# A change to a kernel

A Trainium2 kernel in raw Bass. Each change is traced through the code before it is run; then its result is given, and at the end why.

## The inputs

From the reference program:

~~~python
D_MODEL = 1024
BATCH = 1
SEQ = 256
DEPTH = 2
GRID_W = 64
CTX_LEN = 256
N_EVEN = (DEPTH + 1) // 2
N_ODD = DEPTH // 2
N_MOD = 9
D_FF = 2816
D_POOL = D_MODEL // 4
POOL_WINDOWS = (2, 4, 8, 16)
N_POOL_GROUPS = len(POOL_WINDOWS)
POOL_GROUP_DIM = D_POOL // N_POOL_GROUPS
D_HGRN = D_MODEL - D_POOL
HGRN_HEAD_DIM = 128
N_HGRN_HEADS = D_HGRN // HGRN_HEAD_DIM
HGRN_CHUNK = 64
D_IN_AB = D_POOL + 5 * D_HGRN
D_GMLP = D_MODEL
GMLP_CHUNK = 128
GMLP_GROUP_DIM = 128
N_GMLP_GROUPS = D_GMLP // GMLP_GROUP_DIM
EPS = 1e-6
kernel_name = 'hybrid_pool_hgrn2_gmlp_macaron_dit'
_drawn_inputs = setup_inputs
def setup_inputs(seed: int = 0) -> dict:
    key = jax.random.key(seed)
    ks = jax.random.split(key, 23)
    D = D_MODEL
    def nrm(k, shape, scale):
        return jax.random.normal(k, shape, jnp.float32) * scale
    return {
        'x': nrm(ks[0], (BATCH, SEQ, D), 1.0),
        'c': nrm(ks[1], (BATCH, D), 1.0),
        'ctx': nrm(ks[2], (BATCH, CTX_LEN, D), 1.0),
        'c_ctx': nrm(ks[3], (D,), 1.0),
        'mod_w': nrm(ks[4], (DEPTH, D, N_MOD * D), 0.5 * D ** -0.5),
        'mod_b': nrm(ks[5], (DEPTH, N_MOD * D), 0.02),
        'norm_g': 1.0 + nrm(ks[6], (DEPTH, 3, D), 0.05),
        'ffn_w1': nrm(ks[7], (DEPTH, 2, D, D_FF), D ** -0.5),
        'ffn_w3': nrm(ks[8], (DEPTH, 2, D, D_FF), D ** -0.5),
        'ffn_w2': nrm(ks[9], (DEPTH, 2, D_FF, D), D_FF ** -0.5),
        'ab_w_in': nrm(ks[10], (N_EVEN, D, D_IN_AB), D ** -0.5),
        'pool_w': nrm(ks[11], (N_EVEN, N_POOL_GROUPS, POOL_GROUP_DIM, POOL_GROUP_DIM), POOL_GROUP_DIM ** -0.5),
        'pool_scale': 1.0 + nrm(ks[12], (N_EVEN, D_POOL), 0.05),
        'hgrn_lb': nrm(ks[13], (N_EVEN + 1, 2, D_HGRN), 1.0),
        'hgrn_norm_g': 1.0 + nrm(ks[14], (N_EVEN, D_HGRN), 0.05),
        'ab_w_out': nrm(ks[15], (N_EVEN, D_POOL + D_HGRN, D), (D_POOL + D_HGRN) ** -0.5),
        'gmlp_w_in': nrm(ks[16], (N_ODD, D, 2 * D_GMLP), D ** -0.5),
        'gmlp_ln_g': 1.0 + nrm(ks[17], (N_ODD, D_GMLP), 0.05),
        'gmlp_ln_b': nrm(ks[18], (N_ODD, D_GMLP), 0.02),
        'gmlp_w_s': nrm(ks[19], (N_ODD, N_GMLP_GROUPS, GMLP_CHUNK, GMLP_CHUNK), GMLP_CHUNK ** -0.5),
        'gmlp_b_s': 1.0 + nrm(ks[20], (N_ODD, N_GMLP_GROUPS, GMLP_CHUNK), 0.05),
        'gmlp_w_out': nrm(ks[21], (N_ODD, D_GMLP, D), D_GMLP ** -0.5),
        'final_g': 1.0 + nrm(ks[22], (D,), 0.05),
    }
def setup_inputs(seed=0):
    import zlib
    import numpy as np
    out = dict(_drawn_inputs(seed))
    spreads = {}
    factors = {'ctx': 7.239,
     'c_ctx': 7.534,
     'pool_scale': 8.0,
     'hgrn_lb': 4.617,
     'hgrn_norm_g': 6.335,
     'gmlp_ln_g': 5.536,
     'gmlp_ln_b': 34.142,
     'gmlp_b_s': 5.619}
    for name, (base, spread) in spreads.items():
        noise = np.random.default_rng([zlib.crc32(name.encode()), seed]).standard_normal(out[name].shape)
        drawn = base * np.exp(spread * noise) if base else spread * noise
        out[name] = jnp.asarray(drawn.astype(out[name].dtype))
    for name, factor in factors.items():
        out[name] = (out[name] * factor).astype(out[name].dtype)
    return out
~~~

## The kernel

This version passes the check below. Parts that the changes do not touch are left out, as marked.

~~~python
from contextlib import ExitStack
import numpy as np
import concourse.bass as bass
from concourse import mybir
F32 = mybir.dt.float32
F32R = mybir.dt.float32r
U8 = mybir.dt.uint8
ALU = mybir.AluOpType
ACT = mybir.ActivationFunctionType
AX = mybir.AxisListType
P = 128
D = 1024
KC = D // P
LAT = 256
CTX = 256
BOTH = LAT + CTX
FF = 2816
NF = FF // P
NF_FIRST = 12
POOL_TILES = 2
HEADS = 6
DH = 128
GRID_W = 64
PAD = 8
ROWS = LAT // GRID_W
RW = GRID_W + 2 * PAD
N_MOD = 9
GROUPS = 8
EPS = 1e-6
LEVELS = 8
SLOTS = 4
FIRST_PAIRS = KC
C_NORM, C_LB, C_HG, C_PS, C_C, C_CC, N_PAR = 0, 48, 72, 78, 80, 88, 96
class Step:
    def __init__(self, kind, layer, pA, pB, pEnd):
        self.kind, self.layer, self.pA, self.pB, self.pEnd = kind, layer, pA, pB, pEnd
def plan():
    steps, p, q = [], FIRST_PAIRS, 0
    def ffn(layer, j, T, f0, nf):
        nonlocal p, q
        s = Step("ffn", layer, p, p + nf, p + nf + nf // 2)
        s.j, s.T, s.f0, s.nf, s.q0 = j, T, f0, nf, q
        p += nf + nf // 2
        q += nf
        steps.append(s)
    def mix(kind, layer, n_in, n_out):
        nonlocal p
        steps.append(Step(kind, layer, p, p + n_in, p + n_in + n_out))
        p += n_in + n_out
# ... lines 50 to 57 left out
STEPS, N_PAIRS = plan()
JOBS = [(0, v, m) for m in (2, 3, 4) for v in (0, 1)] + [(0, 0, m) for m in range(5, 9)] \
    + [(1, 0, m) for m in range(9)]
JOBS_AT = {0: ((6, (0, 1)), (12, (2, 3))), 1: ((8, (6, 7)),), 3: ((8, (10, 11)),), 4: ((12, (14, 15)),), 6: ()}
JOBS_BEFORE = {0: (), 1: (4, 5), 2: (8, 9), 3: (), 4: (12, 13), 5: (16, 17), 6: (18,)}
def build(nc, t):
    stack = ExitStack()
    with stack:
        _build(nc, t, stack)
def _build(nc, t, stack):
    def sb(name, shape, dt=F32, within=stack):
        return within.enter_context(nc.sbuf_tensor(name, shape, dt))
# ... lines 70 to 73 left out
    w_hi = sb("w_hi", [P, SLOTS, D], F32R)
# ... lines 75 to 122 left out
    py = sb("py", [P, POOL_TILES, LAT], within=part)
# ... lines 124 to 149 left out
    ps = stack.enter_context(nc.psum_tensor("ps", [P, 8, 512], F32))
    sem = {name: stack.enter_context(nc.semaphore(name)) for name in (
# ... lines 152 to 162 left out
    def tok(T):
        return slice(0, T)
    def y_at(T, d):
        if T == BOTH:
            return ps[:, 4 + d if d < 4 else d - 4, :]
        return ps[:, 4 + d // 2, LAT * (d % 2):LAT * (d % 2) + LAT]
    def square_at(d, T):
        i = d % 6
        return (sq, act_s, hm)[i // 2][:, i % 2, tok(T)]
    def first_out(m):
        return ps[0:2, 1:3, :] if m == 0 else ps[0:2, 6:8, :]
    def out_rows(n):
        return ps[:, 2 * n:2 * n + 2, :].rearrange("p a b -> p (a b)")
    def ssq_bank(T):
        return 4 if T == BOTH else 0
    def mod_cols(layer, ctx, m):
        row = 2 if layer else ctx
        return mods[:, row, m * KC:(m + 1) * KC]
    def h_at(buf, T, f):
        return buf[:, f * T:(f + 1) * T] if isinstance(f, int) else buf[:, bass.ds(f * T, T)]
    def ap3(buf, width, offset, *dims):
        return bass.AP(buf, offset, [[width, P], *[list(d) for d in dims]])
    def picked_k(par_, B, lat_only, ctx_only=False):
        n, off = (LAT if lat_only or ctx_only else BOTH), par_ * 2 * BOTH + (LAT if ctx_only else 0)
        return ap3(Kd, 4 * BOTH, off, (2 * B, n // (2 * B)), (BOTH + B, 2), (1, B))
    def picked_q(par_, B):
        return ap3(Qd, 4 * LAT, par_ * 2 * LAT, (2 * B, LAT // (2 * B)), (LAT + B, 2), (1, B))
    def blocks(B):
        return (Fg, 2 * BOTH, 0) if B == 1 else (Fb, 2 * BOTH, block_at(B))
    def block_at(B):
        at, b = 0, 2
        while b < B:
            at += 2 * BOTH // b
            b *= 2
        return at
    def other_k(B, ctx_only=False):
        buf, width, at = blocks(B)
        n = BOTH // B
        pairs, skip = (CTX // (2 * B), LAT // B) if ctx_only else (n // 2, 0)
        return ap3(buf, width, at + skip + 1, (2, pairs), (n - 1, 2), (0, B))
    def other_q(B):
        buf, width, at = blocks(B)
        n = BOTH // B
        return ap3(buf, width, at + n + 1, (2, LAT // B // 2), (-n - 1, 2), (0, B))
    def as3(ap, B):
        return ap.rearrange("p (n two b) -> p n two b", two=2, b=B)
    def in_pairs(e, p0, n, body):
        done = 0
        if n >= 4:
            with e.Fori(0, n // 2) as i:
                body(i * 2, p0 % 2)
                body(i * 2 + 1, (p0 + 1) % 2)
            done = n // 2 * 2
        for l in range(done, n):
            body(l, (p0 + l) % 2)
    def with_jobs(e, si, first, body, take):
        s, at = STEPS[si], first
        for until, jobs in JOBS_AT[si] + ((s.nf, ()),):
            part_ = lambda l, parity, off=at: body(l + off, parity)
            in_pairs(e, s.pA + at, until - at, part_)
            take(jobs)
            at = until
    block = stack.enter_context(nc.Block())
    @block.sync
    def _(sp):
# ... lines 228 to 231 left out
        sp.dma_start(xin[:, 2:4, :], t["ctx"].rearrange("(n p) d -> p n d", p=P)).then_inc(sem["xin_full"], 16)
        def load(n, slot, src, free=True):
            if free:
                sp.wait_ge(sem["lo_done"], n - (SLOTS - 1))
            dst = w_raw[:, slot, :]
            if len(src.shape) == 3:
                dst = dst.rearrange("p (k c) -> p k c", k=KC)
            sp.dma_start(dst, src).then_inc(raw_full[slot], 16)
        def cols(w, c):
            v = w.rearrange("(k p) c -> p k c", p=P)
            return v[:, :, c * P:(c + 1) * P] if isinstance(c, int) else v[:, :, bass.ds(c * P, P)]
        def rows(w, r):
            return w[r * P:(r + 1) * P, :] if isinstance(r, int) else w[bass.ds(r * P, P), :]
# ... lines 245 to 252 left out
        for s in STEPS:
            if s.kind == "ffn":
                w1, w3, w2 = t["w1"][s.layer, s.j], t["w3"][s.layer, s.j], t["w2"][s.layer, s.j]
                def up(l, parity):
                    for j, w in enumerate((w1, w3)):
                        load(2 * (s.pA + l) + j, 2 * parity + j, cols(w, l + s.f0))
                def down(l, parity):
                    for j in range(2):
                        load(2 * (s.pB + l) + j, 2 * parity + j, rows(w2, l * 2 + (s.f0 + j)))
                in_pairs(sp, s.pA, s.nf, up)
                if s.pEnd == N_PAIRS:
                    sp.wait_ge(sem["tile_used"], 2 * s.pA + SLOTS)
                    sp.dma_start(g_out[:, :], t["final_g"][None, :].to_broadcast((P, D))).then_inc(sem["g_out_in"], 16)
                in_pairs(sp, s.pB, s.nf // 2, down)
# ... lines 267 to 281 left out
            else:
                def columns(l, parity, off=0):
                    for j in range(2):
                        c = l * 2 + (j + KC) if off == 0 else l * 2 + j
                        load(2 * (s.pA + off + l) + j, 2 * parity + j, cols(t["gmlp_w_in"], c))
                for l in range(2):
                    columns(l, (s.pA + l) % 2)
                sp.wait_ge(sem["tile_used"], 2 * s.pA + SLOTS)
                sp.dma_start(ws[:, :, :], t["gmlp_w_s"].rearrange("g p q -> p g q")).then_inc(sem["gm_in"], 16)
                for dst, src in ((ln_g, t["gmlp_ln_g"]), (ln_b, t["gmlp_ln_b"]), (bs, t["gmlp_b_s"])):
# ... lines 292 to 302 left out
    def _(pool):
        pool.wait_ge(sem["act_setup"], 1)
        for n in range(SLOTS):
            pool.wait_ge(sem["hi_done"], n + 1)
            nc.gpsimd.tensor_tensor(w_lo[:, n, :], w_raw[:, n, :], w_hi[:, n, :].bitcast(F32), ALU.subtract).then_inc(sem["lo_done"], 1)
        pool.wait_ge(sem["tile_used"], 2 * FIRST_PAIRS + SLOTS)
        pool.sem_inc(sem["pool_held"], 1)
        def load(w, col, kk):
            src = w.rearrange("(k p) c -> p k c", p=P)[:, 2 * kk:2 * kk + 2]
            src = src[:, :, col] if isinstance(col, slice) else src[:, :, bass.ds(col, D)]
            pool.dma_start(m_raw[:, kk % 2, :, :], src).then_inc(m_full[kk % 2], 16)
# ... lines 314 to 341 left out
            def two(i, j):
                if len(vecs) == 2:
                    for v in vecs:
                        job(w, (i + m0) * D, v, j + v, (j0 + v) % 2)
                else:
                    for r in range(2):
                        job(w, (i * 2 + (m0 + r)) * D, vecs[0], j + r, (j0 + r) % 2)
# ... lines 349 to 358 left out
        def split(pair):
            for j in range(2):
                slot = 2 * ((s.pA + pair) % 2) + j
                pool.wait_ge(sem["hi_done"], 2 * (s.pA + pair) + j + 1)
                nc.gpsimd.tensor_tensor(w_lo[:, slot, :], w_raw[:, slot, :], w_hi[:, slot, :].bitcast(F32),
                                        ALU.subtract).then_inc(sem["lo_done"], 1)
        for pair in (1, 2, 3):
# ... lines 366 to 381 left out
    def _(act):
        def split(n, slot):
            act.wait_ge(raw_full[slot], raw_count(n, slot))
            act.wait_ge(sem["tile_used"], n + 1)
            nc.scalar.activation(w_hi[:, slot, :], w_raw[:, slot, :], ACT.Copy).then_inc(sem["hi_done"], 1)
        def split_next(l, p0, parity):
            for j in range(2):
                split((l + (p0 + 1)) * 2 + j, 2 * (1 - parity) + j)
        def publish(u, dst, bias=None):
            act.wait_ge(sem["t_done"], u + 1)
            if bias is None:
                nc.scalar.activation(dst, tbuf[:, u % 3, :], ACT.Copy).then_inc(sem["xhi_done"], 1)
            else:
                nc.scalar.activation(dst, tbuf[:, u % 3, :], ACT.Identity, bias=bias).then_inc(sem["xhi_done"], 1)
        def norm_rms(nrm, ev, T, beside=lambda d: None):
            nc.scalar.activation(stat[:, 6:7], eps[:, 0:1], ACT.Sqrt)
            for d in range(KC):
                act.wait_ge(sem["x_upd"], 8 * ev + d + 1)
                if d >= 6:
                    act.wait_ge(sem["sq_used"], SQ_MMS * nrm + d - 5)
                nc.scalar.activation(square_at(d, T), xT[:, d, tok(T)], ACT.Square).then_inc(sem["sq_done"], 1)
                beside(d)
            act.wait_ge(sem["sq_used"], SQ_MMS * (nrm + 1))
            nc.scalar.activation(rms[:, tok(T)], ps[:, ssq_bank(T), tok(T)], ACT.Sqrt, bias=eps[:, 0:1],
                                 scale=1.0 / D).then_inc(sem["rms_done"], 1)
        def norm(nrm, ev, T, shifts, u0, between=None):
            if nrm:
                norm_rms(nrm, ev, T)
            if between:
                between()
            for u, (k, c) in enumerate(norm_units(T)):
                publish(u0 + u, xn_hi[:, k, c * LAT:(c + 1) * LAT], shifts[c][:, k:k + 1])
# ... lines 414 to 421 left out
        for l in range(1, FIRST_PAIRS):
            split_next(l, 0, l % 2)
        act.wait_ge(sem["tile_used"], 2 * FIRST_PAIRS + SLOTS)
        nc.scalar.activation(mod_row[:, D:2 * D].rearrange("p (a b) -> p a b", a=2), first_out(1), ACT.Copy).then_inc(sem["row_copied"], 1)
        for si, s in enumerate(STEPS):
            if s.kind == "ffn":
                if not (si == 1):
                    norm(NRM[si], EV_BEFORE[si], s.T, shift_of(mod_cols, s.layer, 6 * s.j, s.T),
                         U0[si])
                def up(l, parity):
                    split_next(l, s.pA, parity)
                    act.wait_ge(sem["tile_used"], (l + s.pA) * 2 + 1 + SLOTS)
                    act.wait_ge(sem["gated"], l + (s.q0 + 1))
                    nc.scalar.activation(act_s[:, parity, tok(s.T)], ps[:, 2 * parity, tok(s.T)],
                                         ACT.Silu).then_inc(sem["silu_done"], 1)
                    act.wait_ge(sem["gated"], l + (s.q0 + 3))
                    nc.scalar.activation(h_at(h_hi, s.T, l), hm[:, parity, tok(s.T)],
                                         ACT.Copy).then_inc(sem["hhi_done"], 1)
# ... lines 440 to 445 left out
            elif s.kind == "ab":
                def split_pair(pair):
                    for j in range(2):
                        split(2 * (s.pA + pair) + j, 2 * ((s.pA + pair) % 2) + j)
                norm(NRM[si], EV_BEFORE[si], BOTH, shift_of(mod_cols, 0, 3, BOTH), U0[si], lambda: split_pair(1))
                def bank(pair, j):
                    return ps[:, 2 * ((s.pA + pair) % 2) + j, :]
                def projected(pair, j):
                    act.wait_ge(sem["tile_used"], 2 * (s.pA + pair) + SLOTS + 1 + j)
                def gathers(h, levels):
                    for L in levels:
                        B = 1 << (L - 1)
# ... lines 458 to 461 left out
                        else:
                            act.wait_ge(sem["k_upd"], 7 * h + L - 1)
                        nc.scalar.activation(as3(Kc[:, L, :], B), picked_k(h % 2, B, True), ACT.Copy).then_inc(sem["gathered"], 1)
                        if L == 1:
                            act.wait_ge(sem["q_init"], h + 1)
# ... lines 467 to 469 left out
                def forget_sigmoid(h, j):
                    if j == 0 and h >= 1:
                        act.wait_ge(sem["f_done"], 2 * h)
                    projected(1 + 2 * h, j)
                    nc.scalar.activation(act_s[:, j, :], bank(1 + 2 * h, j), ACT.Sigmoid).then_inc(sem["sig_done"], 1)
                def gate_sigmoid(g, j):
                    projected(13 + g, j)
                    if g == 0:
                        act.wait_ge(sem[("q_init", "vt_done")[j]], HEADS)
                    else:
                        act.wait_ge(sem["g_done"], 2 * g - 1 + j)
                    nc.scalar.activation(hm[:, j, 0:LAT], bank(13 + g, j)[:, 0:LAT], ACT.Sigmoid).then_inc(sem["g_sig"], 1)
                def outputs(h):
                    act.wait_ge(sem["o_done"], h + 1)
                    nc.scalar.activation(osq, ps[:, 6, 0:LAT], ACT.Square)
                    nc.scalar.activation(Os[:, h, :], ps[:, 6, 0:LAT], ACT.Copy).then_inc(sem["o_copied"], 1)
                def output_rms(h):
                    act.wait_ge(sem["oss_done"], h + 1)
                    if h >= 1:
                        act.wait_ge(sem["o_scaled"], h)
                    nc.scalar.activation(orms, ps[:, 7, 0:LAT], ACT.Sqrt, bias=eps[:, 0:1], scale=1.0 / DH).then_inc(sem["orms_done"], 1)
# ... lines 491 to 530 left out
                for c in range(KC):
                    publish(U0[si] + 16 + c, mix_hi[:, c, :])
                    if c == 3:
                        gate_sigmoid(2, 0)
# ... lines 535 to 540 left out
            else:
                norm(NRM[si], EV_BEFORE[si], LAT, shift_of(mod_cols, 1, 3, LAT), U0[si])
                act.wait_ge(sem["ws_t"], 1)
                nc.scalar.activation(wsT[:, :, :], ps[:, 5:7, :].rearrange("p a (g q) -> p (a g) q", q=P), ACT.Copy).then_inc(sem["wsT_done"], 1)
                def gelu(l, j):
                    act.wait_ge(sem["tile_used"], 2 * (s.pA + l) + (j + 1 + SLOTS))
                    if l < 4:
                        if l:
                            act.wait_ge(sem["vt_done"], HEADS + 2 * (l - 1) + j + 1)
                        dst, done = hm[:, j, 0:LAT], sem["v_gelu"]
                    else:
                        dst, done = Ug[:, 2 * (l - 4) + j, :], sem["u_done"]
                    nc.scalar.activation(dst, ps[:, 2 * ((s.pA + l) % 2) + j, 0:LAT], ACT.Gelu_apprx_tanh).then_inc(done, 1)
                def ln_squares(n):
                    act.wait_ge(sem["ln_d"], n + 1)
                    nc.scalar.activation(ps[:, 4:6, :].rearrange("p a b -> p (a b)"), Vt[:, n, :], ACT.Square,
                                         bias=stat[:, 2 + n:3 + n], accum_out=stat[:, 4 + n:5 + n]).then_inc(sem["ln_a"], 1)
# ... lines 558 to 567 left out
                for g in range(GROUPS):
                    publish(U0[si] + 8 + g, xn_hi[:, g, 0:LAT])
                    if g in OUT_SPLITS:
                        l = OUT_SPLITS.index(g)
# ... lines 572 to 581 left out
    def _(dve):
        chain = [0]
        def link(ins):
            chain[0] += 1
            ins.then_inc(sem["dve_chain"], 1)
            dve.wait_ge(sem["dve_chain"], chain[0])
        def split(n, slot):
            dve.wait_ge(sem["hi_done"], n + 1)
            nc.vector.tensor_tensor(w_lo[:, slot, :], w_raw[:, slot, :], w_hi[:, slot, :].bitcast(F32),
                                    ALU.subtract).then_inc(sem["lo_done"], 1)
        def split_next(l, p0, parity):
            for j in range(2):
                split((l + (p0 + 1)) * 2 + j, 2 * (1 - parity) + j)
        def slot_read(u):
            if u >= 3:
                dve.wait_ge(sem["xn_done"], u - 2)
        def publish(u, dst_hi, dst_lo, bias=None):
            dve.wait_ge(sem["xhi_done"], u + 1)
            hi = dst_hi.bitcast(F32)
            if bias is None:
                ins = nc.vector.tensor_tensor(dst_lo, tbuf[:, u % 3, :], hi, ALU.subtract)
            else:
                ins = nc.vector.scalar_tensor_tensor(out=dst_lo, in0=tbuf[:, u % 3, :], scalar=bias, in1=hi,
                                                     op0=ALU.add, op1=ALU.subtract)
            ins.then_inc(sem["xn_done"], 1)
        def norm_sums(nrm, T):
            for d in range(SQ_MMS, KC):
                dve.wait_ge(sem["sq_done"], 8 * nrm + d + 1)
                total = square_at(SQ_MMS - 1, T)
                nc.vector.tensor_tensor(total, total, square_at(d, T), ALU.add).then_inc(sem["sq_sum"], 1)
                if d < KC - 1:
                    dve.wait_ge(sem["sq_sum"], (KC - SQ_MMS) * nrm + d - SQ_MMS + 1)
        def norm_rstd(nrm, T, half=None):
            x = tok(T) if half is None else slice(half * LAT, (half + 1) * LAT)
            dve.wait_ge(sem["rms_done"], nrm + 1)
            ins = nc.vector.reciprocal(rstd[:, x], rms[:, x])
            if half != 0:
                ins.then_inc(sem["rstd_done"], 1)
                dve.wait_ge(sem["rstd_done"], nrm + 1)
# ... lines 621 to 625 left out
            def scaled(u):
                k, c = units[u]
                slot_read(u0 + u)
                nc.vector.scalar_tensor_tensor(out=tbuf[:, (u0 + u) % 3, :], in0=xT[:, k, c * LAT:(c + 1) * LAT],
                                               scalar=scales[c][:, k:k + 1], in1=rstd[:, c * LAT:(c + 1) * LAT],
                                               op0=ALU.mult, op1=ALU.mult).then_inc(sem["t_done"], 1)
# ... lines 632 to 650 left out
        def take_jobs(jobs):
            if jobs:
                dve.wait_ge(sem["mod_red"], jobs[-1] + 3)
            for j in jobs:
                layer, vec, m = JOBS[j]
                finish_mod(2 if layer else vec, m, ps[:, 7, (j % 2) * KC:(j % 2 + 1) * KC]).then_inc(sem["mod_fin"], 1)
                dve.wait_ge(sem["mod_fin"], j + 2)
        def evict(ev, T, tiles, gates):
            per_bank = BOTH // T
            for d in range(KC):
                if d == KC - per_bank:
                    dve.wait_ge(sem["tile_used"], tiles + SLOTS)
                elif d % per_bank == 0:
                    dve.wait_ge(sem["y_ready"], Y0[ev] + d // per_bank + 1)
# ... lines 665 to 672 left out
        link(nc.vector.memset(eps[:, :], EPS))
        for s_, n_ in ((sem["tile_used"], SLOTS), (sem["gated"], 2), (sem["mod_red"], 2), (sem["acc_done"], 1)):
            dve.sem_inc(s_, n_)
        dve.wait_ge(sem["turned_in"], 1)
# ... lines 677 to 696 left out
        norm_rstd(0, BOTH, 0)
        dve.wait_ge(sem["lo_done"], SLOTS)
        for l in range(1, FIRST_PAIRS - 1):
            split_next(l, 0, l % 2)
# ... lines 701 to 705 left out
        split(2 * FIRST_PAIRS, 0)
        dve.wait_ge(sem["tile_used"], 2 * FIRST_PAIRS + SLOTS)
        nc.vector.tensor_copy(mod_row[:, 0:D].rearrange("p (a b) -> p a b", a=2), first_out(0)).then_inc(sem["row_copied"], 1)
        split(2 * FIRST_PAIRS + 1, 1)
# ... lines 710 to 718 left out
        for si, s in enumerate(STEPS):
            if s.kind == "ffn":
                m0 = 0 if s.j == 0 else 6
                if si != 1:
                    norm(NRM[si], s.T, shift_of(mod_cols, s.layer, m0 + 1, s.T), shift_of(mod_cols, s.layer, m0, s.T), U0[si])
                take_jobs(JOBS_BEFORE[si])
                def up(l, parity):
                    split_next(l, s.pA, parity)
                    dve.wait_ge(sem["silu_done"], l + (s.q0 + 1))
                    dve.wait_ge(sem["tile_used"], (l + s.pA) * 2 + 2 + SLOTS)
                    dve.wait_ge(sem["lo_done"], (l + s.pA) * 2 + 2)
                    nc.vector.tensor_tensor(hm[:, parity, tok(s.T)], act_s[:, parity, tok(s.T)], ps[:, 2 * parity + 1, tok(s.T)],
                                            ALU.mult).then_inc(sem["gated"], 1)
                    dve.wait_ge(sem["hhi_done"], l + (s.q0 + 1))
                    nc.vector.tensor_tensor(h_at(h_lo, s.T, l), hm[:, parity, tok(s.T)], h_at(h_hi, s.T, l).bitcast(F32),
                                            ALU.subtract).then_inc(sem["hlo_done"], 1)
# ... lines 735 to 738 left out
            elif s.kind == "ab":
                norm(NRM[si], BOTH, shift_of(mod_cols, 0, 4, BOTH), shift_of(mod_cols, 0, 3, BOTH), U0[si])
                take_jobs(JOBS_BEFORE[si])
                nc.vector.memset(xp[:, :, :], 0.0)
                nc.vector.memset(pw[:, :, :], 0.0).then_inc(sem["pool_w"], 1)
                def bank(pair, j):
                    return ps[:, 2 * ((s.pA + pair) % 2) + j, :]
# ... lines 746 to 759 left out
                def updates(h):
# ... lines 761 to 763 left out
                    for L in range(1, LEVELS):
                        B = 1 << (L - 1)
# ... lines 766 to 777 left out
                    dve.wait_ge(sem["k_upd"], 7 * h + 7)
                    k = picked_k(hp, P, False, True)
                    nc.vector.tensor_tensor(k, k, other_k(P, True), ALU.mult).then_inc(sem["k_final"], 1)
                def forget(h, j):
                    hp, c = h % 2, j * HEADS + h
                    dve.wait_ge(sem["sig_done"], 2 * h + j + 1)
                    if h >= 1:
                        dve.wait_ge(sem["q_upd"], 7 * h)
                    link(nc.vector.tensor_scalar(Fg[:, j, :], act_s[:, j, :], one_lb[:, c:c + 1], lb[:, c:c + 1],
                                                 ALU.mult, ALU.add))
                    if j == 0 and h >= 2:
                        dve.wait_ge(sem["kt_done"], h - 1)
                    nc.vector.tensor_scalar(Kd[:, hp, j, :], Fg[:, j, :], -1.0, 1.0, ALU.mult, ALU.add).then_inc(sem["f_done"], 1)
                def gate(g, j):
                    dve.wait_ge(sem["g_sig"], HEADS + 2 * g + j + 1)
                    nc.vector.tensor_tensor(Gs[:, 2 * g + j, :], bank(13 + g, j)[:, 0:LAT], hm[:, j, 0:LAT], ALU.mult).then_inc(sem["g_done"], 1)
# ... lines 794 to 813 left out
                def scaled_output(h):
                    dve.wait_ge(sem["orms_done"], h + 1)
                    link(nc.vector.reciprocal(orstd, orms))
                    dve.wait_ge(sem["o_copied"], h + 1)
                    nc.vector.scalar_tensor_tensor(out=Os[:, h, :], in0=Os[:, h, :], scalar=par[:, C_HG + h:C_HG + h + 1],
                                                   in1=orstd, op0=ALU.mult, op1=ALU.mult).then_inc(sem["o_scaled"], 1)
                dve.wait_ge(sem["tile_used"], 2 * s.pA + SLOTS + 1)
                dve.wait_ge(sem["pool_w"], 1)
                nc.vector.tensor_copy(rows_of(xp, 0), bank(0, 0)[:, 0:LAT].rearrange("p (r c) -> p r c", r=ROWS)).then_inc(sem["pool_in"], 1)
# ... lines 823 to 845 left out
                gate(1, 1)
                u0 = U0[si] + 16
                def mixed(c):
                    slot_read(u0 + c)
                    if c < POOL_TILES:
                        ins = nc.vector.tensor_scalar(tbuf[:, (u0 + c) % 3, :], py[:, c, :], par[:, C_PS + c:C_PS + c + 1], None, ALU.mult)
                    else:
                        if c % 2 == 0:
                            dve.wait_ge(sem["g_done"], c)
                        dve.wait_ge(sem["o_scaled"], c - 1)
                        ins = nc.vector.tensor_tensor(tbuf[:, (u0 + c) % 3, :], Os[:, c - 2, :], Gs[:, c - 2, :], ALU.mult)
                    ins.then_inc(sem["t_done"], 1)
# ... lines 858 to 874 left out
            else:
                norm(NRM[si], LAT, [mod_cols(1, 0, 4)], [mod_cols(1, 0, 3)], U0[si])
                take_jobs(JOBS_BEFORE[si])
                def turned(l):
                    for j in range(2):
                        dve.wait_ge(sem["vt_done"], HEADS + 2 * l + j + 1)
                        g = 2 * l + j
                        nc.vector.tensor_copy(Vt[:, :, g * P:(g + 1) * P],
                                              ps[:, 2 * ((s.pA + l) % 2) + j, 0:LAT].rearrange("p (a b) -> p a b", a=2)).then_inc(sem["v_copied"], 1)
                def mean(n):
                    link(nc.vector.tensor_reduce(stat[:, n:n + 1], Vt[:, n, :], AX.X, ALU.add))
                    nc.vector.tensor_scalar(stat[:, 2 + n:3 + n], stat[:, n:n + 1], -1.0 / D, None, ALU.mult).then_inc(sem["ln_d"], 1)
                def centred(n):
                    dve.wait_ge(sem["ln_a"], n + 1)
                    dve.wait_ge(sem["ln_d"], n + 1)
                    nc.vector.scalar_tensor_tensor(out=Vt[:, n, :], in0=Vt[:, n, :], scalar=stat[:, 2 + n:3 + n], in1=ln_g[:, :],
                                                   op0=ALU.add, op1=ALU.mult).then_inc(sem["ln_c"], 1)
                def normalised(n):
                    dve.wait_ge(sem["ln_c"], n + 1)
                    nc.vector.scalar_tensor_tensor(out=Vt[:, n, :], in0=Vt[:, n, :], scalar=stat[:, 4 + n:5 + n], in1=ln_b[:, :],
                                                   op0=ALU.mult, op1=ALU.add).then_inc(sem["ln_done"], 1)
                for l in range(8):
# ... lines 897 to 906 left out
                    if l == 6:
# ... lines 908 to 911 left out
                        normalised(1)
                u0 = U0[si] + 8
                def gated(g):
                    dve.wait_ge(sem["sv_done"], g + 1)
                    slot_read(u0 + g)
                    bias = ap3(bs, D, g * P, (0, 2), (1, P))
                    link(nc.vector.tensor_tensor(sv[:, g % 2, :].rearrange("p (a b) -> p a b", a=2),
                                                 ps[:, g % 4, 0:LAT].rearrange("p (a b) -> p a b", a=2), bias, ALU.add))
                    nc.vector.tensor_tensor(tbuf[:, (u0 + g) % 3, :], sv[:, g % 2, :], Ug[:, g, :], ALU.mult).then_inc(sem["t_done"], 1)
                dve.wait_ge(sem["tile_used"], 2 * s.pB + SLOTS)
                gated(0)
                for g in range(GROUPS):
# ... lines 924 to 928 left out
                        split_next(l, s.pB, (s.pB + l) % 2)
                split_next(3, s.pB, (s.pB + 3) % 2)
                evict(EV[si], LAT, 2 * s.pEnd, [mod_cols(1, 0, 5)])
        dve.wait_ge(sem["g_out_in"], 16)
        for n in range(2):
            dve.wait_ge(sem["out_rms"], n + 1)
            link(nc.vector.reciprocal(stat[:, 2 + n:3 + n], stat[:, n:n + 1]))
            nc.vector.scalar_tensor_tensor(out=yo[:, n, :], in0=out_rows(n), scalar=stat[:, 2 + n:3 + n], in1=g_out[:, :],
                                           op0=ALU.mult, op1=ALU.mult).then_inc(sem["yo_done"], 1)
    @block.tensor
    def _(pe):
        def product(out, st_hi, st_lo, mv_hi, mv_lo, start, stop, shared=False):
            nc.tensor.matmul(out, st_lo, mv_hi, start=start, stop=False, skip_group_check=shared)
            nc.tensor.matmul(out, st_hi, mv_lo, start=False, stop=False, skip_group_check=shared)
            return nc.tensor.matmul(out, st_hi, mv_hi, start=False, stop=stop, skip_group_check=shared)
        def tile_ready(n):
            pe.wait_ge(sem["lo_done"], n + 1)
        def project(n, slot, T):
            tile_ready(n)
            for k in range(KC):
                w = slice(k * P, (k + 1) * P)
                last = product(ps[:, slot, 0:T], w_hi[:, slot, w], w_lo[:, slot, w],
                               xn_hi[:, k, 0:T], xn_lo[:, k, 0:T], k == 0, k == KC - 1)
            last.then_inc(sem["tile_used"], 1)
        def project_first(n0, widths, xn0, per_chunk):
            for i in range(len(widths)):
                tile_ready(n0 + i)
            for k in range(KC):
                pe.wait_ge(sem["xn_done"], xn0 + (k + 1) * per_chunk)
                for i, T in enumerate(widths):
                    slot, w = (n0 + i) % SLOTS, slice(k * P, (k + 1) * P)
                    last = product(ps[:, slot, 0:T], w_hi[:, slot, w], w_lo[:, slot, w],
                                   xn_hi[:, k, 0:T], xn_lo[:, k, 0:T], k == 0, k == KC - 1, shared=True)
                    if k == KC - 1:
                        last.then_inc(sem["tile_used"], 1)
        def down(n, slot, T, hi, lo, start, stop):
            tile_ready(n)
            per_bank = BOTH // T
            for d in range(KC):
                w = slice(d * P, (d + 1) * P)
                last = product(y_at(T, d), w_hi[:, slot, w], w_lo[:, slot, w], hi, lo,
                               start and d % per_bank == 0, stop, shared=True)
                if stop and d % per_bank == per_bank - 1 and d < KC - 1:
                    last.then_inc(sem["y_ready"], 1)
            last.then_inc(sem["tile_used"], 1)
        def norm(nrm, T):
            for d in range(SQ_MMS):
                if d < SQ_MMS - 1:
                    pe.wait_ge(sem["sq_done"], 8 * nrm + d + 1)
                else:
                    pe.wait_ge(sem["sq_sum"], (KC - SQ_MMS) * (nrm + 1))
                nc.tensor.matmul(ps[:, ssq_bank(T), tok(T)], ones[:, :], square_at(d, T),
                                 start=(d == 0), stop=(d == SQ_MMS - 1)).then_inc(sem["sq_used"], 1)
        def take_jobs(jobs):
            if jobs:
                pe.wait_ge(sem["mod_fin"], jobs[0] + 1)
            for j in jobs:
                pe.wait_ge(sem["acc_done"], j + 2)
                for c in range(KC):
                    mm = nc.tensor.matmul(ps[:, 7, (j % 2) * KC + c:(j % 2) * KC + c + 1], m_acc[:, j % 2, c * P:(c + 1) * P], ones[:, 0:1],
                                          start=True, stop=True)
                mm.then_inc(sem["mod_red"], 1)
        pe.wait_ge(sem["consts"], 16)
        pe.wait_ge(sem["params"], 32)
        pe.wait_ge(sem["dve_chain"], 1)
        nc.tensor.transpose(ps[:, 0, 0:N_PAR], par_rows[0:N_PAR, :], ident[0:N_PAR, 0:N_PAR])
        R = N_MOD * KC
        for l in range(2):
            mm = nc.tensor.transpose(ps[:, 0, P + l * P:P + l * P + R], mb_rows[0:R, l, :], ident[0:R, 0:R])
        mm.then_inc(sem["turned_in"], 1)
        pe.wait_ge(sem["xin_full"], 32)
        for k in range(KC):
            if k >= 4:
                pe.wait_ge(sem["x_upd"], k - 3)
            for n in range(4):
                mm = nc.tensor.transpose(ps[:, X_BANKS[k % 4], n * P:(n + 1) * P], xin[:, n, k * P:(k + 1) * P], ident[:, :])
            mm.then_inc(sem["turned_in"], 1)
        norm(0, BOTH)
        pe.wait_ge(sem["silu_split"], 1)
        for k in range(KC):
            for m in range(2):
                n = 2 * k + m
                tile_ready(n)
                for half in range(2):
                    c = slice(half * 512, half * 512 + 512)
                    last = product(first_out(m)[:, half, :], silu_hi[:, 2 * k:2 * k + 2], silu_lo[:, 2 * k:2 * k + 2],
                                   w_hi[:, n % SLOTS, c], w_lo[:, n % SLOTS, c], k == 0, k == KC - 1)
                last.then_inc(sem["tile_used"], 1)
        pe.wait_ge(sem["row_copied"], 2)
        for c in range(2 * KC):
            mm = nc.tensor.transpose(ps[:, 5, 2 * c:2 * c + 2], mod_row[:, c * P:(c + 1) * P], ident[0:2, 0:2])
        mm.then_inc(sem["first_turned"], 1)
        for si, s in enumerate(STEPS):
            if s.kind == "ffn":
                if si > 1:
                    norm(NRM[si], s.T)
                    take_jobs(JOBS_BEFORE[si])
                elif si == 1:
                    pe.wait_ge(sem["x_upd"], 8 * EV[0] + 4)
                    take_jobs(JOBS_BEFORE[si])
                    pe.wait_ge(sem["x_upd"], 8 * EV[0] + 8)
                pe.wait_ge(sem["gated"], s.q0 + 2)
                par0 = s.pA % 2
                if si == 1:
                    for j in range(2):
                        project(2 * s.pA + j, 2 * par0 + j, s.T)
                else:
                    project_first(2 * s.pA, (s.T, s.T), U0[si], s.T // LAT)
                def up(l, parity):
                    pe.wait_ge(sem["gated"], l + (s.q0 + 1))
                    for j in range(2):
                        project((l + s.pA) * 2 + j, 2 * parity + j, s.T)
                with_jobs(pe, si, 1, up, take_jobs)
                pe.wait_ge(sem["mod_fin"], jobs_taken(si) + 1)
                if s.T == BOTH:
                    pe.wait_ge(sem["gated"], s.q0 + s.nf + 2)
                def add(l, parity, start=False, stop=False, skip=0):
                    for j in range(2):
                        f = (l + skip) * 2 + j
                        pe.wait_ge(sem["hlo_done"], f + (s.q0 + 1))
                        down((l + (s.pB + skip)) * 2 + j, 2 * parity + j, s.T, h_at(h_hi, s.T, f), h_at(h_lo, s.T, f),
                             start and j == 0, stop and j == 1)
                n = s.nf // 2
                add(0, s.pB % 2, start=True)
                in_pairs(pe, s.pB + 1, n - 2, lambda l, parity: add(l, parity, skip=1))
                add(n - 1, (s.pB + n - 1) % 2, stop=True)
            elif s.kind == "ab":
                norm(NRM[si], BOTH)
                take_jobs(JOBS_BEFORE[si])
                def banks_free(pair):
                    if pair == 2:
                        pe.wait_ge(sem["pool_in"], 2)
                    elif pair == 15:
                        pe.wait_ge(sem["g_done"], 2)
                    elif pair % 2:
                        pe.wait_ge(sem["sig_done"], pair - 1)
                    elif pair:
                        pe.wait_ge(sem["q_read"], pair // 2 - 1)
                        pe.wait_ge(sem["v_done"], pair // 2 - 1)
                def project_one(pair, j, T):
                    project(2 * (s.pA + pair) + j, 2 * ((s.pA + pair) % 2) + j, T)
                def levels(h, groups):
                    for b in groups:
# ... lines 1072 to 1077 left out
                        if b < 4:
                            for L in (2 * b, 2 * b + 1):
                                for n in range(2):
                                    at = (L % 2) * 2 * P + n * P
                                    x = slice(n * P, (n + 1) * P)
                                    mm = nc.tensor.matmul(ps[:, 4 + i % 2, at:at + P], Kc[:, L, x], Qc[:, L, x], start=True, stop=True)
                        else:
                            for n in range(2):
                                mm = nc.tensor.matmul(ps[:, 4 + i % 2, n * P:(n + 1) * P], Kc[:, LEVELS, n * P:(n + 1) * P],
                                                      Qc[:, LEVELS, (1 - n) * P:(2 - n) * P], start=True, stop=True)
                        mm.then_inc(sem["lvl_done"], 1)
                def turned_keys(h):
                    pe.wait_ge(sem["k_final"], h + 1)
                    if h >= 1:
                        pe.wait_ge(sem["orms_done"], h)
                    else:
                        pe.wait_ge(sem["mod_fin"], jobs_taken(si) + 1)
                    for d in range(2):
                        for n in range(2):
                            mm = nc.tensor.transpose(ps[:, 7, (2 * d + n) * P:(2 * d + n + 1) * P],
                                                     Kd[:, h % 2, d, LAT + n * P:LAT + (n + 1) * P], ident[:, :])
                    mm.then_inc(sem["kt_done"], 1)
                def states(h):
                    pe.wait_ge(sem["kt_copied"], h + 1)
                    pe.wait_ge(sem["v_done"], h + 1)
                    for d in range(2):
                        for n in range(2):
                            mm = nc.tensor.matmul(ps[:, 7, d * DH:(d + 1) * DH], kT[:, 2 * d + n, :], Vd[:, h % 2, 2 + n, :],
                                                  start=(n == 0), stop=(n == 1))
                    mm.then_inc(sem["s_done"], 1)
                def outputs(h):
                    hp = h % 2
                    pe.wait_ge(sem["s_copied"], h + 1)
                    pe.wait_ge(sem["q_final"], h + 1)
                    pe.wait_ge(sem["cp_done"], 5 * h + 5)
                    if h >= 1:
                        pe.wait_ge(sem["o_copied"], h)
                    else:
                        pe.wait_ge(sem["pooled"], 1)
                    o = ps[:, 6, :]
                    nc.tensor.matmul(o[:, 0:LAT], Sd[:, 0, :], Qd[:, hp, 1, :], start=True, stop=False, skip_group_check=True)
                    nc.tensor.matmul(o[:, 0:LAT], Sd[:, 1, :], Qd[:, hp, 0, :], start=False, stop=False, skip_group_check=True)
                    for n in range(2):
                        x, y = slice(n * P, (n + 1) * P), slice((1 - n) * P, (2 - n) * P)
                        nc.tensor.matmul(o[:, x], Vd[:, hp, n, :], Am[:, n, :], start=False, stop=False, skip_group_check=True)
                        mm = nc.tensor.matmul(o[:, y], Vd[:, hp, n, :], Ax[:, n, :], start=False, stop=(n == 1), skip_group_check=True)
                    mm.then_inc(sem["o_done"], 1)
                def output_squares(h):
                    pe.wait_ge(sem["o_copied"], h + 1)
                    nc.tensor.matmul(ps[:, 7, 0:LAT], ones[:, :], osq, start=True, stop=True).then_inc(sem["oss_done"], 1)
                project_first(2 * s.pA, (LAT, LAT, BOTH), U0[si], 2)
                project_one(1, 1, BOTH)
                for h in range(HEADS):
                    qv = 2 + 2 * h
                    banks_free(qv)
                    project_one(qv, 0, LAT)
                    project_one(qv, 1, BOTH)
                    if h == 0:
                        pe.wait_ge(sem["py_done"], 1)
                        pe.wait_ge(sem["pool_w"], 1 + 64)
                        for c in range(POOL_TILES):
                            mm = nc.tensor.matmul(ps[:, 6, c * LAT:(c + 1) * LAT], pw[:, c, :], py[:, c, :], start=True, stop=True)
                        mm.then_inc(sem["pm_done"], 1)
                    else:
                        outputs(h - 1)
                    pe.wait_ge(sem["v_raw"], h + 1)
                    for n in range(4):
                        mm = nc.tensor.transpose(ps[:, 2 * ((s.pA + qv) % 2) + 1, n * P:(n + 1) * P], hm[:, 1, n * P:(n + 1) * P], ident[:, :])
                    mm.then_inc(sem["vt_done"], 1)
                    T = BOTH if h < HEADS - 1 else LAT
                    banks_free(qv + 1)
                    project_one(qv + 1, 0, T)
                    levels(h, (0, 1))
                    if h >= 1:
                        output_squares(h - 1)
# ... lines 1153 to 1158 left out
                project_one(14, 0, LAT)
                project_one(14, 1, LAT)
                outputs(HEADS - 1)
                banks_free(15)
                project_one(15, 0, LAT)
                output_squares(HEADS - 1)
                project_one(15, 1, LAT)
                pe.wait_ge(sem["orms_done"], HEADS)
                for c in range(KC):
                    pe.wait_ge(sem["xn_done"], U0[si] + 16 + c + 1)
                    down(2 * s.pB + c, (2 * s.pB + c) % SLOTS, LAT, mix_hi[:, c, :], mix_lo[:, c, :], c == 0, c == KC - 1)
            else:
                norm(NRM[si], LAT)
                take_jobs(JOBS_BEFORE[si])
                pe.wait_ge(sem["gm_in"], 64)
                for g in range(GROUPS):
                    mm = nc.tensor.transpose(ps[:, 5 + g // 4, (g % 4) * P:(g % 4 + 1) * P], ws[:, g, :], ident[:, :])
                mm.then_inc(sem["ws_t"], 1)
                def turn(l):
                    for j in range(2):
                        pe.wait_ge(sem["v_gelu"], 2 * l + j + 1)
                        for n in range(2):
                            mm = nc.tensor.transpose(ps[:, 2 * ((s.pA + l) % 2) + j, n * P:(n + 1) * P], hm[:, j, n * P:(n + 1) * P], ident[:, :])
                        mm.then_inc(sem["vt_done"], 1)
                project_first(2 * s.pA, (LAT, LAT), U0[si], 1)
                for l in range(1, 8):
                    for j in range(2):
                        if 2 <= l < 6:
                            pe.wait_ge(sem["v_copied"], 2 * (l - 2) + j + 1)
                        elif l >= 6:
                            pe.wait_ge(sem["u_done"], 2 * (l - 6) + j + 1)
                        project(2 * (s.pA + l) + j, 2 * ((s.pA + l) % 2) + j, LAT)
                    if 1 <= l <= 4:
                        turn(l - 1)
                def spatial(g):
                    if g < 4:
                        pe.wait_ge(sem["u_done"], 8)
                    else:
                        pe.wait_ge(sem["t_done"], U0[si] + 8 + g - 3)
                    for n in range(2):
                        mm = nc.tensor.matmul(ps[:, g % 4, n * P:(n + 1) * P], Vt[:, n, g * P:(g + 1) * P], wsT[:, g, :],
                                              start=True, stop=True)
                    mm.then_inc(sem["sv_done"], 1)
                pe.wait_ge(sem["wsT_done"], 1)
                pe.wait_ge(sem["ln_done"], 2)
                for g in range(4):
                    spatial(g)
                pe.wait_ge(sem["mod_fin"], jobs_taken(si) + 1)
                for c in range(KC):
                    pe.wait_ge(sem["xn_done"], U0[si] + 8 + c + 1)
                    down(2 * s.pB + c, (2 * s.pB + c) % SLOTS, LAT, xn_hi[:, c, 0:LAT], xn_lo[:, c, 0:LAT], c == 0, c == KC - 1)
                    if c < 4:
                        spatial(c + 4)
        for n in range(2):
            for k in range(KC):
                pe.wait_ge(sem["x_upd"], 8 * EV[6] + k + 1)
                mm = nc.tensor.transpose(out_rows(n)[:, k * P:(k + 1) * P], xT[:, k, n * P:(n + 1) * P], ident[:, :])
            mm.then_inc(sem["yt_done"], 1)
EV = {0: 1, 1: 2, 2: 3, 3: 4, 4: 5, 5: 6, 6: 7}
EV_BEFORE = {0: 0, 2: 2, 3: 3, 4: 4, 5: 5, 6: 6}
SQ_MMS = 5
Y0 = {1: 0, 2: 7, 3: 14, 4: 17, 5: 20, 6: 23, 7: 26}
NRM = {0: 0, 2: 1, 3: 2, 4: 3, 5: 4, 6: 5, 7: 6}
U0 = {0: 0, 1: 16, 2: 16, 3: 40, 4: 48, 5: 56, 6: 72}
X_BANKS = (1, 2, 3, 6)
DVE_PARAMS, DVE_LB = 2, 4
FIRST_SPLITS = (1, 3, 5, 6)
OUT_SPLITS = (1, 4, 6)
MIX_SPLITS = (4, 6, 7)
AB = 2
def jobs_taken(si):
    done = [j for i in JOBS_BEFORE if i <= si for j in JOBS_BEFORE[i]]
    done += [j for i in JOBS_AT if i <= si for _, jobs in JOBS_AT[i] for j in jobs]
    return max(done) + 1
def norm_units(T):
    return [(k, c) for k in range(KC) for c in range(T // LAT)]
def shift_of(mod_cols, layer, m, T):
    return [mod_cols(layer, c, m) for c in range(T // LAT)]
def raw_count(n, slot):
    return (n - slot) * (16 // SLOTS) + 16
def rows_of(xp, c):
    return xp[:, c, :].rearrange("p (r w) -> p r w", r=ROWS)[:, :, PAD:PAD + GRID_W]
def pool_windows(nc, dve, link, xp, xs, py, inv_cnt, sem):
    for c in range(POOL_TILES):
        cur, width = xp[:, c, :], 1
        n = ROWS * RW
        windows = ((2, 4), (8, 16))[c]
        for i in range(4):
            nxt = xs[:, i % 2, 0:n - width]
            link(nc.vector.tensor_tensor(nxt, cur[:, 0:n - width], cur[:, width:n], ALU.add))
            n -= width
            width *= 2
            cur = xs[:, i % 2, 0:n]
            if width in windows:
# ... lines 1253 to 1266 left out
def constants():
# ... lines 1268 to 1270 left out
    for L in range(1, LEVELS):
        B = 1 << (L - 1)
# ... lines 1273 to 1279 left out
def kernel(x, c, ctx, c_ctx, mod_w, mod_b, norm_g, ffn_w1, ffn_w3, ffn_w2, ab_w_in, pool_w, pool_scale,
# ... lines 1281 to 1284 left out
    def flat(a, *shape):
        return np.ascontiguousarray(np.asarray(a).reshape(shape))
# ... lines 1287 to 1297 left out
    for name, a in arrays.items():
        t[name] = nc.dram_tensor(f"in_{name}", a.shape, mybir.dt.from_np(a.dtype), kind="ExternalInput").ap()
    t["out"] = nc.dram_tensor("out_y", (LAT, D), F32, kind="ExternalOutput").ap()
# ... lines 1301 to 1304 left out
~~~

## The check

Each version is built for the chip and then run in the instruction-level simulator with its race detector on. The run must end, and the outputs must be finite and agree with the reference within bounds. A version can fail by a data race, a semaphore race, a deadlock, NaN or inf, wrong values, a read of memory that it has not written, or a refusal by the build. The simulator fills memory that was never written with NaN and refuses most reads of bytes that still belong to an earlier tile.

## Change 1, to the kernel above

~~~diff
--- before.py
+++ after.py
@@ -950,9 +950,11 @@
                 last = product(ps[:, slot, 0:T], w_hi[:, slot, w], w_lo[:, slot, w],
                                xn_hi[:, k, 0:T], xn_lo[:, k, 0:T], k == 0, k == KC - 1)
             last.then_inc(sem["tile_used"], 1)
-        def project_first(n0, widths, xn0, per_chunk):
+        def project_first(n0, widths, xn0, per_chunk, si):
             for i in range(len(widths)):
                 tile_ready(n0 + i)
+            for _ in range(KEEP_WARM[si]):
+                nc.tensor.matmul(ps[:, 6, 0:LAT], w_hi[:, n0 % SLOTS, 0:P], w_hi[:, n0 % SLOTS, 0:LAT], start=True, stop=True)
             for k in range(KC):
                 pe.wait_ge(sem["xn_done"], xn0 + (k + 1) * per_chunk)
                 for i, T in enumerate(widths):
@@ -1033,7 +1035,7 @@
                     for j in range(2):
                         project(2 * s.pA + j, 2 * par0 + j, s.T)
                 else:
-                    project_first(2 * s.pA, (s.T, s.T), U0[si], s.T // LAT)
+                    project_first(2 * s.pA, (s.T, s.T), U0[si], s.T // LAT, si)
                 def up(l, parity):
                     pe.wait_ge(sem["gated"], l + (s.q0 + 1))
                     for j in range(2):
@@ -1125,7 +1127,7 @@
                 def output_squares(h):
                     pe.wait_ge(sem["o_copied"], h + 1)
                     nc.tensor.matmul(ps[:, 7, 0:LAT], ones[:, :], osq, start=True, stop=True).then_inc(sem["oss_done"], 1)
-                project_first(2 * s.pA, (LAT, LAT, BOTH), U0[si], 2)
+                project_first(2 * s.pA, (LAT, LAT, BOTH), U0[si], 2, si)
                 project_one(1, 1, BOTH)
                 for h in range(HEADS):
                     qv = 2 + 2 * h
@@ -1180,7 +1182,7 @@
                         for n in range(2):
                             mm = nc.tensor.transpose(ps[:, 2 * ((s.pA + l) % 2) + j, n * P:(n + 1) * P], hm[:, j, n * P:(n + 1) * P], ident[:, :])
                         mm.then_inc(sem["vt_done"], 1)
-                project_first(2 * s.pA, (LAT, LAT), U0[si], 1)
+                project_first(2 * s.pA, (LAT, LAT), U0[si], 1, si)
                 for l in range(1, 8):
                     for j in range(2):
                         if 2 <= l < 6:
@@ -1225,6 +1227,7 @@
 FIRST_SPLITS = (1, 3, 5, 6)
 OUT_SPLITS = (1, 4, 6)
 MIX_SPLITS = (4, 6, 7)
+KEEP_WARM = {0: 24, 2: 20, 3: 28, 4: 16, 5: 12, 6: 20}
 AB = 2
 def jobs_taken(si):
     done = [j for i in JOBS_BEFORE if i <= si for j in JOBS_BEFORE[i]]
~~~

### Trace

1. Hunks in order:
 - `project_first` gains `si` and, after its `tile_ready` waits, issues `KEEP_WARM[si]` matmuls. Each reads `w_hi[:, n0 % SLOTS, ...]`, writes `ps[:, 6, 0:LAT]` with `start=True, stop=True`, and has no increment.
 - The ffn, ab and last-branch (gMLP) call sites pass `si`.
 - `KEEP_WARM` has keys 0, 2, 3, 4, 5, 6. No other semaphore, buffer or shape changes.

2. Names and operands. Is the missing key 1 a fault? At `si == 1` the ffn branch calls `project`, not `project_first`, so the lookup never sees 1. `KEEP_WARM` is at module level, so it exists when `kernel` runs. The stationary operand is [128,128] and the moving one [128,256], both F32R in SBUF. The output is 256 fp32, 1 KiB of one 2 KiB bank. `product` already pairs `w_hi` slices with F32R operands. Legal.

3. Who writes the `w_hi` bytes? `tile_ready(n0)` waits `lo_done` >= n0+1, and each `lo_done` increment follows a subtract that waited on `hi_done` for that tile. For step 0, n0 = 16, slot 0, and the wait is `lo_done` 17. Refilling the slot needs `act.wait_ge(sem["tile_used"], n + 1)`, which only advances past this tile after its projection, later on PE. The Trainium skill's TensorE page says matmuls start and complete in program order, so the warm reads end before that increment. Closed.

4. Bank 6 in step 0. Earlier users are the x transposes (`X_BANKS` holds 6) and `first_out(1)`, banks 6 and 7. The first are read before `norm(0, BOTH)` finishes, through `x_upd`, `sq_done`, `sq_sum`. The second is read by the ACT copy that increments `row_copied`, and PE has `wait_ge(sem["row_copied"], 2)`. The turned columns go to bank 5. Closed for 24 matmuls.

5. Bank 6 in steps 2, 3, 4 and 6. The previous occupant is `y_at`: bank 6 is d=2 for BOTH, d=4 and 5 for LAT. Can a warm write pass the evict read? The interior of `evict` is partly left out. PE's last `norm` matmul waits `sq_sum` at 3*(nrm+1). That sum needs all eight squares, and each square waits `x_upd` up to 8*ev+8. ACT's squares and DVE's sums therefore come after the evict's updates. `ssq_bank` is 4 or 0, and jobs use bank 7. In ab, head outputs in bank 6 are also released by `o_copied` before the down projection. Projections use banks 0 to 3. Nothing is open in bank 6, so the `start` clearing harms no group. Closed there.

6. Bank 6 in step 5, the gMLP. PE order is `norm`, `take_jobs`, `gm_in` 64, then eight transposes to `ps[:, 5 + g // 4, (g % 4) * P:...]`. Groups 0 to 3 fill bank 5 and groups 4 to 7 fill bank 6; g=4 takes columns 0:128 and g=5 takes 128:256. Then `ws_t` goes up, and `project_first` issues 12 matmuls onto `ps[:, 6, 0:256]`, exactly groups 4 and 5.

7. Has ACT read them by then? ACT runs the whole `norm`, eight `publish` calls included, then `act.wait_ge(sem["ws_t"], 1)` and copies `ps[:, 5:7, :]` into `wsT`, incrementing `wsT_done`. PE's only printed `wsT_done` wait stands before `spatial`, long after. Between `ws_t` and the warm writes, PE waits only on `lo_done`.

8. Could `lo_done` imply the copy? The first pair would have to be split after it. Ffn `split_next(l, s.pA, parity)` splits pair pA+l+1, one ahead, so a step's first pair is prepared by its predecessor. Nothing printed in ACT's gMLP branch splits before the copy, and some later lines are left out. The per-chunk `xn_done` wait is inside the k loop, after the warm matmuls. No printed line orders the write after the read.

9. Effect. The 12 writes need only weights already split, whereas ACT must first publish eight chunks. So the writes normally land first, and `wsT` groups 4 and 5 would hold weight products. If they overlap the read, PE and ACT meet in one bank and quadrant, which the PSUM page of the Trainium skill calls a collision.

10. Weighing: steps 0, 2, 3, 4 and 6 close. Step 5 leaves PE's bank-6 write and ACT's bank-6 read unordered. Wrong gating values would follow, but the race detector should meet the unordered pair first. The forecast is a data race on PSUM bank 6 in the gMLP step.

Verdict before the run: it fails with a data race (chance of passing: 4 in 100).

### Result

The version failed with a data race.

~~~text
PsumBankConflict: PSUM bank conflict (core 0): Activation READ(ps) and the earlier PE WRITE(ps) both use PSUM bank 6, partitions 0-31, and nothing orders them: the earlier instruction is PE instruction #6360 and engine Activation is only synchronized with PE instructions through #6348.
Prior Instruction I-10097 :  PE Matmult out=[dt.float32@ps_set+3072:[[4096, 128], [1, 256]]] in=[dt.float32r@w_hi_set+2048:[[4096, 128], [1, 256]], dt.float32r@w_hi_set+2048:[[4096, 128], [1, 128]]] start_tensor_calc=True stop_tensor_calc=True tile_size=(128, 128) tile_position=(0, 0) 
Current Instruction I-3077 : ACT Activation wait:S[ws_t]>=1 out=[dt.float32@wsT_set:[[1024, 128], [1, 1024]]] in=[dt.float32@ps_set+2560:[[4096, 128], [1, 1024]], 0, 1, 0] func=ActivationFunctionType.Copy  update:S[wsT_done]++1
~~~

## Trying a fix

Steps 6 to 8 found this fault. The earlier write, PE #6360 at `ps_set+3072`, ends `KEEP_WARM[5]`'s twelve matmuls. Activation I-3077, ordered only through PE #6348, reads banks 5 and 6 from `ps_set+2560` into `wsT`. Step 5's warm writes need a free bank.

~~~diff
--- before.py
+++ after.py
@@ -955,5 +955,5 @@
                 tile_ready(n0 + i)
             for _ in range(KEEP_WARM[si]):
-                nc.tensor.matmul(ps[:, 6, 0:LAT], w_hi[:, n0 % SLOTS, 0:P], w_hi[:, n0 % SLOTS, 0:LAT], start=True, stop=True)
+                nc.tensor.matmul(ps[:, 4 if si == 5 else 6, 0:LAT], w_hi[:, n0 % SLOTS, 0:P], w_hi[:, n0 % SLOTS, 0:LAT], start=True, stop=True)
             for k in range(KC):
                 pe.wait_ge(sem["xn_done"], xn0 + (k + 1) * per_chunk)
~~~

In step 5 bank 4 last held `y_at`, whose evict precedes `sq_sum` and so the warm writes. `ssq_bank(LAT)` is 0, the jobs use bank 7, and `ln_squares` reaches bank 4 only behind `ln_d`, likely after every `v_copied` and hence PE's `vt_done`. The counts do not change. The risk is step 6, which the failing run may not have reached, and left-out lines that use bank 4. Step 6 has the same evict order as step 4, so a pass is likely. Chance of passing: 92 in 100.

The patched version passed the check.

The run confirms the cure: the gMLP's twelve warm matmuls stay, in bank 4 instead of bank 6, and no reported conflict remains. Steps up to 6 now pass too, though bank 4's later order rested partly on left-out lines. Nothing of the change is given up. A `wsT_done` wait before the matmuls, in step 5 alone, would also mend it, but would hold them behind ACT's eight publishes. The patched version was not run on a chip.

## Why change 1 failed

A PSUM bank and quadrant that another engine reads may be written again only after that reader is known to have finished, and `ws_t` reports only the producer. In the passing kernel, PE's `wait_ge(sem["wsT_done"], 1)` stands before `down` next writes bank 6.

A chip would be harmed too (not run): an earlier write destroys two groups, and the Trainium skill's PSUM page makes an overlap in one bank and quadrant a collision.

The trace in hindsight. The forecast was right. Steps 6 and 7 decided it, and they hold. Step 8 leaned on left-out ACT lines for the claim that `lo_done` does not imply the copy; the message settles it, since nothing orders the pair. The PE write ran before the copy, the order that step 9 expected. PE had issued the warm matmuls of kernel steps 0, 2, 3 and 4 before the reported write, and the message names none of them, which agrees with trace steps 4 and 5. Kernel step 6 comes after the reported pair; the patched version leaves its warm matmuls in bank 6 and passed, which bears out trace step 5 there, although that step also rested on the partly left-out `evict`.

To carry over. When filler matmuls are added before a phase, list for each call site what their PSUM bank still holds and which PE wait shows that its reader has finished. A semaphore raised by the producer does not show that, and here `wsT_done` was waited on only later.
